# A change to a kernel

A Trainium2 kernel in raw Bass. Each change is traced through the code before it is run; then its result is given, and at the end why.

## The inputs

From the reference program:

~~~python
D_MODEL = 1024
BATCH = 1
SEQ = 256
DEPTH = 1
HEAD_DIM = 64
GRID_W = 64
NA_HEADS = 8
NA_WIN_ROWS = 8
NA_WIN_COLS = 16
NA_QCOL_BLOCK = 16
NA_KCOL_BLOCK = NA_QCOL_BLOCK + NA_WIN_COLS
DIL_CONFIGS = ((128, 1), (512, 4), (2048, 16))
DIL_HEADS_PER_GROUP = 4
DIL_N_GROUPS = len(DIL_CONFIGS)
DIL_QBLOCK = 64
ROT_DIM = HEAD_DIM // 4
ROPE_THETA = 500000.0
NA_WIDTH = NA_HEADS * HEAD_DIM
DIL_WIDTH = DIL_N_GROUPS * DIL_HEADS_PER_GROUP * HEAD_DIM
DIL_OUT_WIDTH = DIL_HEADS_PER_GROUP * HEAD_DIM
IN_WIDTH = 3 * NA_WIDTH + 3 * DIL_WIDTH + 2 * D_MODEL
PEER_HEADS = 8
PEER_NKEYS = 128
PEER_NEXPERTS = PEER_NKEYS * PEER_NKEYS
PEER_QDIM = 256
PEER_TOPK = 16
PEER_CHUNK = 256
PLE_DIM = 256
RMS_EPS = 1e-6
CHUNK = 64
Q_BLOCK = 128
MIX_WIDTH = D_MODEL
POOL_WIDTH = MIX_WIDTH // 2
POOL_WINDOWS = (2, 4, 8, 16)
POOL_GROUPS = len(POOL_WINDOWS)
POOL_GROUP_DIM = POOL_WIDTH // POOL_GROUPS
ATTN_WIDTH = MIX_WIDTH - POOL_WIDTH
DIFF_HEAD_DIM = 64
D_FF = 2816
EPS = 1e-6
def setup_inputs(seed=0):
    out = dict(first_inputs(seed))
    for name, value in second_inputs(seed + 1).items():
        if name != "x":
            out[name + "_2"] = value
    return out
def setup_inputs(seed=0):
    import zlib
    import numpy as np
    out = dict(_drawn_inputs(seed))
    spreads = {}
    factors = {'qk_norm_na': 3.072,
     'qk_norm_dil': 3.832,
     'norm_ple': 5.058,
     'lambda_q1_2': 2.919,
     'conv_b_2': 5.147,
     'pool_scale_2': 2.752,
     'attn_norm_g_2': 3.005,
     'norm_ffn_g_2': 3.534}
    for name, (base, spread) in spreads.items():
        noise = np.random.default_rng([zlib.crc32(name.encode()), seed]).standard_normal(out[name].shape)
        drawn = base * np.exp(spread * noise) if base else spread * noise
        out[name] = jnp.asarray(drawn.astype(out[name].dtype))
    for name, factor in factors.items():
        out[name] = (out[name] * factor).astype(out[name].dtype)
    return out
~~~

## The kernel

This version passes the check below. Parts that the changes do not touch are left out, as marked.

~~~python
import math
from contextlib import ExitStack
import numpy as np
import concourse.bass as bass
from concourse import mybir
T = 256
NEG = -1.0e30
ROT_D = 16
NE = 128
TG = 32
W = T - TG
GROUPS = 128 // TG
NRAW = 4
NSPL = 3
ROUTED = 48
LISTED = 28
BESIDE = 76
RMS_EPS = 1e-6
COLS = {}
_at = 0
for _n, _w in (("nmix", 8), ("nffn", 8), ("nple", 8), ("nmix2", 8), ("nffn2", 8), ("nfin", 8),
               ("qna", 1), ("kna", 1), ("qdil", 1), ("kdil", 1), ("psc", 4), ("ang", 4),
               ("cw0", 44), ("cw1", 44), ("cw2", 44), ("cb", 44), ("lam", 4),
               ("blk", 2), ("o1024", 1), ("o128", 1), ("one", 1), ("invf", 1)):
    COLS[_n] = (_at, _w)
    _at += _w
NCOL = _at
C0 = {}
_at = 0
for _n, _w in (("ident", 128), ("iota", 128), ("permd", 128), ("permr", 128), ("fold", TG)):
    C0[_n] = (_at, _w)
    _at += _w
NC0 = _at
C1 = {}
_at = 0
for _n, _w in (("mna", 64), ("cosd", 256), ("sind", 256), ("mg0", 512), ("mg1", 256), ("mg2", 256)):
    C1[_n] = (_at, _w)
    _at += _w
NC1 = _at
C2 = {}
_at = 0
for _n, _w in (("mdf", 384), ("mean", 1536)):
    C2[_n] = (_at, _w)
    _at += _w
NC2 = _at
DENSE = (("w_in", 8, 30), ("wbna", 4, 8), ("gd", 8, 8), ("wbdil", 2, 8), ("gn", 8, 8), ("wout", 8, 8), ("wq", 8, 16),
         ("wple", 2, 8), ("wpg", 8, 8), ("w_in2", 8, 16), ("wo2", 8, 8), ("wup", 8, 44), ("wdn", 22, 8))
SLOT0 = {}
_at = 0
for _n, _k, _m in DENSE:
    SLOT0[_n] = _at
    _at += _k * _m // 8
NDENSE = _at
def load_order():
    order = [("D", i) for i in range(SLOT0["wple"])]
    order += [("U", u) for u in range(NE)] + [("V", v) for v in range(NE)]
    order += [("D", i) for i in range(SLOT0["wple"], NDENSE)]
    return order
# ... lines 59 to 64 stand in the diff
    if n < EXPERT:
        return n in (1, 3, 5, 7, 9, 11, SLOT0["wout"] + 1, SLOT0["wout"] + 3, SLOT0["wq"] + 1, SLOT0["wq"] + 3)
    if AFTER <= n < SLOT0["wo2"] + 2 * NE:
        return n in (AFTER + 5, *(SLOT0["w_in2"] + 2 * NE + i for i in (1, 2, 3, 4)))
    return n % 2 == 1 and n >= AFTER
def peer_steps():
    u = 0
    while u < ROUTED:
        if u == ROUTED - 2:
            yield "turn", 0
        yield "u", u
        u += 1
    for m in range(W // 4):
        yield "g", m
        while (u - ROUTED) * (W // 4) < (m + 1) * BESIDE:
            yield "u", u
            u += 1
    ahead = 0
    while u < NE:
        if u >= NE - 4:
            yield "a", ahead
            ahead += 1
        yield "u", u
        u += 1
    for j in range(NE):
        while ahead < min(j + 4, NE):
            yield "a", ahead
            ahead += 1
        if j == NE // 2:
            yield "late", 0
        yield "v", j
def gather_slots():
    return {j * 107 // (TG - 1): j for j in range(TG)}
def first_steps():
    yield from (("pair", 0), ("lin", 2), ("qs", 0), ("qs", 1), ("lin", 3), ("qs", 2), ("lin", 4), ("qs", 3),
                ("lin", 5), ("qs", 4), ("lin", 6), ("tot", 0), ("qs", 5), ("lin", 7), ("qs", 6), ("va", 0), ("turn", 0),
                ("qs", 7), ("va", 1), ("stat", 0), ("va", 2), ("ft", 0), ("va", 3), ("fk", 0))
    for n in range(12):
        yield "ld", n
        yield "ev", n
        if n % 2 == 0 and n < 8:
            yield "sc", n // 2
        if n % 2 == 1 and 3 <= n <= 9:
            yield "tp", (n - 3) // 2
# ... lines 109 to 167 left out
    def at(self, *key):
        if self.dry and key not in self.value:
            return None, 0
        name, n = self.value[key]
        return self.sem(name), n
# ... lines 173 to 185 left out
    def wait_ge(self, sem, v):
        if v > 0 and self.seen.get(id(sem), 0) < v:
            self.seen[id(sem)] = v
            self.e.wait_ge(sem, v)
def build(nc, A):
# ... lines 191 to 201 left out
    with ctx:
        K = Count(lambda name: ctx.enter_context(nc.semaphore(name)))
        up, at, place = K.up, K.at, K.place
# ... lines 205 to 213 left out
        SPL = top_.take("SPL", NSPL * 2048, f32r)
# ... lines 215 to 224 left out
        RS = top_.take("RS", 256)
# ... lines 226 to 278 left out
        hrow, grow, erow = RS[:, 0:TG], RS[:, TG:2 * TG], RS[:, 2 * TG:3 * TG].bitcast(u32)
        ar = Arena()
        GB = ar.take("GB", NE * W).rearrange("p (i t) -> p i t", t=W)
        ar.close()
        ar = Arena()
        ar.take("before", ROUTED * W)
# ... lines 285 to 298 left out
        sel = ar.take("sel", 768).rearrange("p (b a n) -> p b a n", b=3, a=2)
# ... lines 300 to 354 left out
        def spl(n):
            at_ = (n % NSPL) * 2048
            return SPL[:, at_:at_ + 1024], SPL[:, at_ + 1024:at_ + 2048]
        ident = con("ident")
        ssq = bank(7)[:, 64:144].rearrange("p (a n) -> p a n", a=2)
        ssq2 = bank(7)[:, 64:72].rearrange("p (a n) -> p a n", a=2)
        RINGS = {"lin": (0, 1), "lin1": (0, 1, 2), "scr1": (3, 4, 5), "pv": (6,), "dtr": (2, 7, 3), "dsc": (4, 5, 3),
                 "va": (2, 6, 0, 1), "vd": (2, 0, 1, 6, 2, 6), "gn": (0, 1, 2, 6),
                 "out": (3, 4, 5), "scr": (2, 3), "fb": (2, 3, 0, 1),
                 "u": (5, 6, 4), "g": (2, 3, 0, 1), "lin4": (5, 6, 0, 1), "qk": (4, 5, 0, 1),
                 "nat": (4, 5, 0, 1), "turn": (7,), "head": (6,), "scr3": (2, 3, 6), "mean": (2, 3), "mean2": (6, 4),
                 "rs2": (6, 4, 5, 7), "wo": (0, 1, 4, 5), "end": (6,),
                 "ple": (2, 3, 5, 6), "pg": (0, 1, 4)}
        order = load_order()
        src = {"D": A["dense"], "U": A["eu"], "V": A["ev"]}
        GAINS = ("nmix", "nffn", "nple", "nmix2", "nffn2", "nfin")
        def bias_of(h, a):
            at_ = 384 * h + 128 * (1 - a)
            return bias[:, at_:at_ + 256]
        def probs_of(tag, i):
            return prob[i // 2 % 2][:, 512 * (i % 2):512 * (i % 2) + 512] if tag == "na" else prob[i % 2]
        def turned_of(tag, i):
            p = probT[i // 2 % 2][:, 512 * (i % 2):512 * (i % 2) + 512] if tag == "na" else probT[i % 2]
            return p.rearrange("p (c t) -> p c t", t=256)
        def qk_column(i):
            return (2 * (i // 2) + 8 * (i % 2)) if i < 8 else 2 * i
        def run(gen):
            for _ in gen:
                pass
        PLAIN = 22
        def walk(cur, nch, kch, split, evac, half=False, pair=False):
            for n in range(nch):
                for _ in range(kch):
                    cur[1] += 1
                    if cur[1] % 8 == 0:
                        if not (pair and n == 1):
                            split(cur[0] + NSPL)
                        if pair and n == 0:
                            split(cur[0] + NSPL + 1)
                        cur[0] += 1
                if half and n % 2 == 0:
                    continue
                evac(n)
                yield
        def walk_late(cur, split, evac):
            for n in range(8):
                evac(n)
# ... lines 402 to 411 stand in the diff
                    evac(n)
        def nothing(*_):
            pass
        def sp_program(e):
            w = Once(e)
            def issue(n):
                kind, j = order[n]
                if n >= NRAW:
                    w.wait_ge(*at("lo", n - NRAW))
                e.dma_start(raw(n), src[kind][j]).then_inc(*up(f"raw{n % NRAW}", ("raw", n), by=16))
            def load_x(i):
                s = slice(512 * i, 512 * i + 512)
                e.dma_start(XTt[:, s], A["xT"][:, s]).then_inc(*up(f"x{i}", ("xt", 0, 2 * i), ("xt", 0, 2 * i + 1), by=16))
            for n in range(NSLOT):
                if n == 1:
                    e.dma_start(CL, A["cols"]).then_inc(*up("cols", ("cols",), by=16))
                    load_x(0)
                    load_x(1)
                if n == 2:
                    load_x(2)
                    load_x(3)
                if n == 3:
                    e.dma_start(CC, A["c0"]).then_inc(*up("c0", ("c0",), by=16))
                if n == 4:
                    e.dma_start(c1[:, 0:576], A["c1"][:, 0:576]).then_inc(*up("c1", ("c1",), by=16))
                    e.dma_start(bsel[0:12, :], A["bsel"]).then_inc(*up("bsel", ("bsel",), by=16))
                if n in (5, 8):
                    k = n // 8
                    e.dma_start(bias[:, 1536 * k:1536 * k + 1536], A["nab"][:, 1536 * k:1536 * k + 1536]).then_inc(
                        *up("nab", ("nab", k), by=16))
                if n == 12:
                    e.dma_start(c1[:, 576:NC1], A["c1"][:, 576:NC1]).then_inc(*up("mg", ("mg",), by=16))
                if n == SLOT0["wq"] + NSPL + NRAW:
                    w.wait_ge(*at("xt", 1, 7))
                    w.wait_ge(*at("used", SLOT0["wq"] - 1))
                    e.dma_start(keysT.rearrange("p a n -> p (a n)"), A["keysT"]).then_inc(*up("keys", ("keys",), by=16))
                if n == EXPERT + NE + LATE + NSPL + NRAW:
                    w.wait_ge(*at("apart", LATE - 1))
                    e.dma_start(pF, A["pT"]).then_inc(*up("p", ("p",), by=16))
                    e.dma_start(c2, A["c2"]).then_inc(*up("c2", ("c2",), by=16))
                    e.dma_start(posi, A["pos"].partition_broadcast(128)).then_inc(*up("pos", ("pos",), by=16))
                    e.dma_start(poolw.rearrange("p g n -> p (g n)"), A["poolw"]).then_inc(*up("poolw", ("poolw",), by=16))
                issue(n)
            for i in range(4):
# ... lines 456 to 459 left out
        def pe_program(e):
# ... lines 461 to 704 left out
            for what, i in peer_steps():
# ... lines 706 to 719 left out
                elif what == "turn":
                    for a in range(2):
                        ps = take("scr", "t3", a)
                        w.wait_ge(*at("selected"))
# ... lines 724 to 726 left out
                elif what == "g":
                    ps = take("g", "g", i)
                    w.wait_ge(*at("weighed", i))
# ... lines 730 to 732 left out
                elif what == "v":
# ... lines 734 to 740 left out
                    if i == NE - 2:
# ... lines 742 to 745 left out
                    if i == NE - 1:
# ... lines 747 to 751 left out
                    for c in range(8):
                        for v, (hi, lo) in zip(vs, parts_v):
                            s = asp[v % 4]
                            t = mm3(bank((0, 1, 4, 7)[c // 2])[:, (c % 2) * 256:(c % 2) * 256 + W],
                                    (hi[:, c, :], lo[:, c, :]), (s[:, 0:W], s[:, 256:256 + W]),
                                    v == 0 and c % 2 == 0, v == NE - 1 and c % 2 == 1, True)
                        if i == NE - 1 and c % 2 == 1:
                            t.then_inc(*up("pe_expert", ("vsum", c // 2),
                                           *[("used", cur[0]), ("used", cur[0] - 1), ("v", i)] * (c == 7)))
                    if i < NE - 1:
# ... lines 762 to 882 left out
        def act_program(e):
            w = Once(e)
            cur = [0, 0]
            def split(n):
                if n >= NSLOT:
                    return
                w.wait_ge(*at("raw", n))
                if n >= NSPL:
                    w.wait_ge(*at("used", n - NSPL))
                e.activation(spl(n)[0], raw(n), ACT.Copy).then_inc(*up("act_high", ("hi", n)))
# ... lines 893 to 911 left out
            def step():
                split(cur[0] + NSPL)
# ... lines 914 to 1027 left out
            def square_x(j):
                def f(n):
                    if n == 0 and j > 1:
                        warm(ACT.Sqrt)
                    if j < 5:
                        if n == 0:
                            w.wait_ge(*at(*(("ev", "bdl", 7) if j == 1 else ("ev", "nat", 3, 1))))
                        if n < 7:
                            ps = psum("out" if j == 1 else "wo", n)[:, 0:256]
                            w.wait_ge(*at("xnew", j, n))
                            e.activation(HX[j][:, 0, n, :], ps, ACT.Copy, scale=col(GAINS[j], n)).then_inc(
                                *up("act_norm", ("xhi", j, n)))
                            e.activation(XT[:, n, :], ps, ACT.Copy).then_inc(*up("act_x", ("xt", j, n)))
                            e.activation(HF[:, n, :], ps, ACT.Square).then_inc(*up("act_square", ("sq", j, n)))
                            return
                        gained(j, n)
                    square(j, n)
                    if j == 5:
                        e.activation(fin[:, n, :], XT[:, n, :], ACT.Copy, scale=col("nfin", n)).then_inc(
                            *up("act_norm", ("fin", n)))
                return f
            run(walk(cur, 8, 8, split, square_x(1), pair=True))
            def q_first(n):
                if n == 0:
                    std(1)
                if n < 8:
                    if n == 0:
                        w.wait_ge(*at("used", SLOT0["wout"] - 1))
                    normed(1, n)
            gq = walk(cur, 16, 8, split, q_first, pair=True)
            for n in range(17):
                next(gq, None)
                if n % 4 == 0 and n:
                    for a in range(2):
                        c4 = n // 4 - 1
                        w.wait_ge(*at("full", "sc", c4, a))
                        e.activation(Ssc[:, a, 4 * c4:4 * c4 + 4, :],
                                     psum("sc", c4, a).rearrange("p (c n) -> p c n", c=4),
                                     ACT.Copy).then_inc(*up("act_copy", ("ev", "sc", c4, a)))
            beside = gather_slots()
            def weighed(m):
                w.wait_ge(*at("marks", m))
                w.wait_ge(*at("ev", "t3", 1))
                for j in range(4):
                    q = e.activation(oh[m % 2][:, 1, j, :], oh[m % 2][:, 1, j, :], ACT.Copy,
                                     scale=T3f[:, 2, 4 * m + j:4 * m + j + 1])
# ... lines 1074 to 1079 stand in the diff
                    ps, t = psum("u", i)[:, 0:W], 4 * gates_before(i)
                    if t < W:
                        e.activation(GB[:, i, t:W], ps[:, t:W],
                                     ACT.Gelu).then_inc(*up("act_gelu", ("gelu", i), *[("ev", "u", i)] * (t == 0)))
                    if t:
                        e.activation(ps[:, 0:t], ps[:, 0:t], ACT.Gelu).then_inc(*up("act_gelu", ("gelu", i)))
                    if i == ROUTED - 12:
                        w.wait_ge(*at("shifted"))
                        e.activation(sel[:, 2], sel[:, 2], ACT.Exp).then_inc(*up("act_exp", ("expg",)))
                    if i == 6:
                        w.wait_ge(*at("hn", 1, 7))
                        e.activation(copies.rearrange("p c (g t) -> p c g t", g=GROUPS),
                                     HF[:, :, W:T].unsqueeze(2).to_broadcast([128, 8, GROUPS, TG]),
                                     ACT.Copy).then_inc(*up("act_copy", ("copies",)))
                    if i in (9, 10):
# ... lines 1095 to 1102 stand in the diff
                    if i >= 4:
                        w.wait_ge(*at("v", i - 4))
                    e.activation(asp[i % 4][:, 0:W], GB[:, i, :], ACT.Copy).then_inc(*up("act_part", ("ahi", i)))
                elif what == "v":
                    if i < NE - 2:
                        split(cur[0] + NSPL)
                    cur[0] += 1
                    if i - 1 in beside:
                        j = beside[i - 1]
                        w.wait_ge(*at("dot", j))
                        e.activation(hrow[:, j:j + 1], hrow[:, j:j + 1], ACT.Gelu).then_inc(*up("act_row", ("hgelu", j)))
                        w.wait_ge(*at("hgelu", j))
                        e.activation(hrow[:, j:j + 1], hrow[:, j:j + 1], ACT.Copy,
                                     scale=grow[:, j:j + 1]).then_inc(*up("act_row", ("hrow", j)))
                    if i == NE - 8:
                        warm(ACT.Sqrt)
                    if i == NE - 16:
                        for k, dst in enumerate((sinr, cosr)):
                            w.wait_ge(*at("angle", k))
                            e.activation(dst, dst, ACT.Sin).then_inc(*up("act_sin", ("sin", k)))
                elif what == "g":
                    n = slots_before(i)
                    w.wait_ge(*at("full", "g", i))
                    w.wait_ge(*at("ev", "t3", 1))
                    e.activation(GB[:, n:NE, 4 * i:4 * i + 4],
                                 psum("g", i).rearrange("p (t i) -> p i t", t=4)[:, n:NE, :],
                                 ACT.Copy).then_inc(*up("act_gates", ("stored", i)))
                    if i + 1 < W // 4:
                        weighed(i + 1)
            w.wait_ge(*at("used", EXPERT + NE - 1))
            for c in range(4):
                gained(2, c)
            split(AFTER + 1)
            split(AFTER + 2)
            for c in range(4, 8):
                gained(2, c)
            fl = walk(cur, 8, 2, split, nothing)
            for c in range(8):
                next(fl)
                if c >= 3:
                    square(2, c - 3)
            for c in range(5, 8):
                square(2, c)
            run(fl)
            def pgate(n):
                if n < 8:
                    w.wait_ge(*at("pgs", n))
                    e.activation(pg[:, n, :], pg[:, n, :], ACT.Sigmoid).then_inc(*up("act_copy", ("sig", n)))
                if n:
                    gained(3, n - 1)
                    square(3, n - 1)
                if n == 8:
                    warm(ACT.Sqrt)
            std(2, ("bank7", 3))
            warm(ACT.Sigmoid)
            run(walk(cur, 8, 8, split, pgate, pair=True))
            pgate(8)
            def raw2(n):
                w.wait_ge(*at("full", "qk2", n))
                e.activation(qk2[:, n, :], psum("qk2", n)[:, 0:256], ACT.Copy).then_inc(*up("act_copy", ("raw2", n)))
            def by_token2(pair):
                by_token("nat", pair, (v2 if pair < 2 else pN)[:, :, (pair % 2) * 256:(pair % 2) * 256 + 256], rT, "ev", "rT")
            def mean(g):
                w.wait_ge(*at("full", "mean", g))
                e.activation(dT[:, g, :], psum("mean", g)[:, 0:256], ACT.Copy).then_inc(*up("act_copy", ("ev", "mean", g)))
            def pool_high(g):
                w.wait_ge(*at("full", "pl", g))
                e.activation(mixT[:, 0, g, :], psum("pl", g)[:, 0:256], ACT.Copy, scale=col("psc", g)).then_inc(
                    *up("act_high", ("plhi", g)))
            def head_high(h):
                w.wait_ge(*at("headed", h))
# ... lines 1174 to 1202 left out
                    w.wait_ge(*at("full", "dt", i))
                    if i >= 2:
                        w.wait_ge(*at("weighted2", i - 2))
                    e.activation(sb3[i % 2], psum("dt", i)[:, 0:384], ACT.Copy).then_inc(*up("act_copy", ("ev", "dt", i)))
                elif what == "nat" and i < 7:
                    step()
                    if i % 2:
                        by_token2(i // 2)
                elif what == "pv":
                    w.wait_ge(*at("full", "dp", i))
                    e.activation(osb[:, i, :], psum("dp", i)[:, 0:256], ACT.Copy).then_inc(*up("act_copy", ("osb", i)))
                    e.activation(osq[i], psum("dp", i)[:, 0:256], ACT.Square).then_inc(
                        *up("act_square", ("osq", i), ("ev", "dp", i)))
                elif what == "mean":
                    mean(i)
                elif what == "heads":
                    w.wait_ge(*at("rs2a"))
                    w.wait_ge(*at("eps"))
                    e.activation(rs2[:, 3], rs2[:, 2], ACT.Sqrt, bias=SM[:, 63:64]).then_inc(*up("act_norm", ("rs2b",)))
            by_token2(3)
            head_high(0)
            head_high(1)
            step()
            head_high(2)
            mean(2)
            head_high(3)
            mean(3)
            for g in range(4):
                pool_high(g)
            run(walk(cur, 8, 8, split, square_x(4), pair=True))
            def up_evac(n):
                f = n // 2
                uv = ub[f % 3].rearrange("p (j t) -> p j t", j=2)
                pv = psum("up", f).rearrange("p (j t) -> p j t", j=2)
                w.wait_ge(*at("full", "up", f))
                if n < PLAIN:
                    w.wait_ge(*at("scaled", f))
                if f >= 3:
                    w.wait_ge(*at("act", f - 3))
                for j in range(2):
                    c = f + 22 * j
                    t = e.activation(uv[:, j, :], pv[:, j, :], ACT.Identity, scale=col("cw2", c), bias=col("cb", c))
                t.then_inc(*up("act_conv", ("conv0", f)))
# ... lines 1246 to 1252 stand in the diff
                e.activation(actT[:, 0, f, :], uv[:, 0, :], ACT.Copy).then_inc(*up("act_conv", ("acthi", f)))
                if 1 <= f < 9:
                    normed(4, f - 1)
            step()
            step()
            std(4, ("bank7", 5))
# ... lines 1259 to 1266 stand in the diff
            w = Once(e)
            cur = [0, 0]
            def split(n):
                if n < NSLOT and low_on_dve(n):
                    hi, lo = spl(n)
                    w.wait_ge(*at("hi", n))
                    e.tensor_tensor(lo, raw(n), hi.bitcast(f32), ALU.subtract).then_inc(*up("dve_low", ("lo", n)))
            def low_of(hi, lo, x, *keys):
                return e.tensor_tensor(lo, x, hi.bitcast(f32), ALU.subtract).then_inc(*up("dve_part", *keys))
            def parts(hi, lo, x, *keys):
                e.tensor_copy(hi, x).then_inc(*up("dve_part", ("phi", *keys[0])))
                w.wait_ge(*at("phi", *keys[0]))
                return low_of(hi, lo, x, *keys)
            def rstd(j):
                w.wait_ge(*at("std", j))
                e.reciprocal(RS, RS).then_inc(*up("dve_norm", ("rstd", j)))
                w.wait_ge(*at("rstd", j))
            def normed(j, c):
                e.scalar_tensor_tensor(HF[:, c, :], XT[:, c, :], col(GAINS[j], c), RS, ALU.mult,
                                       ALU.mult).then_inc(*up("dve_norm", ("hn", j, c)))
            def low(j, c):
                w.wait_ge(*at("hhi", j, c))
                e.tensor_tensor(HS[:, 1, c, :], HF[:, c, :], HS[:, 0, c, :].bitcast(f32),
                                ALU.subtract).then_inc(*up("dve_norm", ("hlo", j, c)))
            def gained(j, c):
                w.wait_ge(*at("xhi", j, c))
                w.wait_ge(*at("cols"))
                e.scalar_tensor_tensor(HX[j][:, 1, c, :], XT[:, c, :], col(GAINS[j], c), HX[j][:, 0, c, :].bitcast(f32),
                                       ALU.mult, ALU.subtract).then_inc(*up("dve_norm", ("xlo", j, c)))
            def sum_up(j, c):
                last = 7 if j < 5 else 6
                acc = bank(7 if j else 5)[:, 256:512]
                w.wait_ge(*at("sq", j, c))
                if c == 0:
                    if j:
                        w.wait_ge(*at("bank7", j))
                    e.tensor_copy(acc, HF[:, 0, :]).then_inc(*up("dve_norm", ("acc", j, 0)))
                else:
                    w.wait_ge(*at("acc", j, c - 1))
                    e.tensor_tensor(acc if c < last else HF[:, 0, :], acc, HF[:, c, :], ALU.add).then_inc(
                        *up("dve_norm", ("acc", j, c) if c < last else ("sqsum", j)))
            def scaled(tag, n, dst, j):
                w.wait_ge(*at("full", tag, n))
# ... lines 1310 to 1319 left out
            def step():
                split(cur[0] + NSPL)
# ... lines 1322 to 1492 left out
            def last_residual(n):
# ... lines 1494 to 1546 left out
            def route():
# ... lines 1548 to 1604 left out
                for a in range(2):
                    e.tensor_tensor(g_[:, a], g_[:, a], ssum[:, 1, a].unsqueeze(2).to_broadcast([128, 8, 16]),
                                    ALU.mult).then_inc(*up("dve_pick", ("selected",)))
# ... lines 1608 to 1613 left out
            def chosen():
                for g in range(GROUPS):
                    c = slice(TG * g, TG * g + TG)
                    r = slice(TG * g, TG * g + TG)
                    e.scalar_tensor_tensor(erow[r, 0:TG], sel[128 - TG:128, 1, 1, c], 128.0, sel[128 - TG:128, 0, 1, c],
                                           ALU.mult, ALU.add).then_inc(*up("dve_pick", ("erow",)))
                    e.tensor_copy(grow[r, :], sel[128 - TG:128, 2, 1, c]).then_inc(*up("dve_pick", ("grow",)))
# ... lines 1621 to 1625 left out
                                psum("g", m).rearrange("p (t i) -> p i t", t=4)[:, 0:n, :],
                                ALU.mult).then_inc(*up("dve_gated", ("gated4", m), ("ev", "g", m)))
            def angles():
                two_pi = 2.0 * math.pi
                p1 = 6.28125
                p2 = math.floor((two_pi - p1) * 2.0 ** 18) / 2.0 ** 18
                p3 = two_pi - p1 - p2
                magic = 12582912.0
                pi_ = 3.1415925
                w.wait_ge(*at("pos"))
                e.tensor_copy(posf, posi).then_inc(*up("dve_angle", ("posf",)))
                yield
                w.wait_ge(*at("posf"))
                e.tensor_scalar(ang, posf, con("invf"), None, ALU.mult).then_inc(*up("dve_angle", ("ang",)))
                yield
                w.wait_ge(*at("ang"))
                for k, (dst, quarter) in enumerate(((sinr, 0.0), (cosr, 0.25))):
                    e.tensor_scalar(kq, ang, 1.0 / two_pi, quarter, ALU.mult, ALU.add).then_inc(*up("dve_angle", ("kq0", k)))
                    yield
                    w.wait_ge(*at("kq0", k))
                    e.tensor_scalar(kq, kq, magic, None, ALU.add).then_inc(*up("dve_angle", ("kq1", k)))
                    yield
                    w.wait_ge(*at("kq1", k))
                    e.tensor_scalar(kq, kq, magic, None, ALU.subtract).then_inc(*up("dve_angle", ("kq2", k)))
                    yield
                    w.wait_ge(*at("kq2", k))
                    e.scalar_tensor_tensor(dst, kq, -p1, ang, ALU.mult, ALU.add).then_inc(*up("dve_angle", ("kq3", k)))
                    yield
                    w.wait_ge(*at("kq3", k))
                    e.scalar_tensor_tensor(dst, kq, -p2, dst, ALU.mult, ALU.add).then_inc(*up("dve_angle", ("kq4", k)))
                    yield
                    w.wait_ge(*at("kq4", k))
                    e.scalar_tensor_tensor(dst, kq, -p3, dst, ALU.mult, ALU.add).then_inc(*up("dve_angle", ("kq5", k)))
                    yield
                    w.wait_ge(*at("kq5", k))
                    if quarter:
                        e.tensor_scalar(dst, dst, math.pi / 2, None, ALU.add).then_inc(*up("dve_angle", ("kq6", k)))
                        yield
                        w.wait_ge(*at("kq6", k))
                    e.tensor_scalar(dst, dst, pi_, -pi_, ALU.min, ALU.max).then_inc(*up("dve_angle", ("angle", k)))
                    yield
            routing, turning, beside = route(), angles(), gather_slots()
            for _ in range(4):
                next(routing)
# ... lines 1670 to 1677 stand in the diff
                                      psum("t3", a)[:, 0:384].rearrange("p (b t) -> p b t", b=3)).then_inc(
                            *up("dve_turn", ("ev", "t3", a)))
# ... lines 1680 to 1685 stand in the diff
                    cur[0] += 1
                    if i >= LISTED - NSPL and (i - LISTED + NSPL) % 3 != 1:
                        next(routing, None)
                    t = 4 * gates_before(i)
                    if t:
                        w.wait_ge(*at("gelu", i))
                        w.wait_ge(*at("stored", t // 4 - 1))
                        e.tensor_tensor(GB[:, i, 0:t], GB[:, i, 0:t], psum("u", i)[:, 0:t],
                                        ALU.mult).then_inc(*up("dve_gated", ("ev", "u", i)))
                elif what == "v":
                    if i < NE - 2:
                        split(cur[0] + NSPL)
                    cur[0] += 1
                    if i in beside:
                        j = beside[i]
                        w.wait_ge(*at("urow", j))
                        w.wait_ge(*at("ev", "xrow", 1))
                        u_ = urow[j % 2]
                        e.scalar_tensor_tensor(u_, u_, 1.0, xrow, ALU.mult, ALU.mult,
                                               accum_out=hrow[:, j:j + 1]).then_inc(*up("dve_row", ("dot", j)))
                    if i - 2 in beside:
                        j = beside[i - 2]
                        w.wait_ge(*at("vrow", j))
                        w.wait_ge(*at("hrow", j))
                        if j == 0:
                            t = e.tensor_scalar(yrow, vrow[0], hrow[:, 0:1], None, ALU.mult)
                        else:
                            w.wait_ge(*at("yrow", j - 1))
                            t = e.scalar_tensor_tensor(yrow, vrow[j % 2], hrow[:, j:j + 1], yrow, ALU.mult, ALU.add)
                        t.then_inc(*up("dve_row", ("yrow", j)))
                    if i >= NE // 2:
                        next(turning, None)
                elif what == "g":
                    if i < W // 4 - 2:
                        marks(i + 2)
                    if i:
                        gated(i - 1)
                    if i == W // 4 - 1:
                        gated(i)
                elif what == "a":
                    w.wait_ge(*at("ahi", i))
                    low_of(asp[i % 4][:, 0:W], asp[i % 4][:, 256:256 + W], GB[:, i, :], ("apart", i))
                elif what == "late":
# ... lines 1729 to 1774 left out
            walk_late(cur, lambda n: split(n) if n < SLOT0["w_in2"] + 2 * NE + 2 else None, pg_add)
# ... lines 1776 to 1779 left out
            split(SLOT0["w_in2"] + 2 * NE + 2)
# ... lines 1781 to 1840 left out
                    w.wait_ge(*at("rs2b"))
                    e.reciprocal(rs2[:, 4], rs2[:, 3]).then_inc(*up("dve_head", ("rs2c",)))
                    w.wait_ge(*at("rs2c"))
                    e.scalar_tensor_tensor(rs2[:, 4], rs2[:, 4], 1.0 - LAM0, rs2[:, 0], ALU.mult,
                                           ALU.mult).then_inc(*up("dve_head", ("rs2",)))
            def headed(h):
                w.wait_ge(*at("full", "rs2", h))
                w.wait_ge(*at("osb", h))
                ps = psum("rs2", h)[:, 0:256]
                e.scalar_tensor_tensor(ps, osb[:, h, :], col("ang", h), ps, ALU.mult, ALU.mult).then_inc(
                    *up("dve_head", ("headed", h)))
            def head_low(h):
                w.wait_ge(*at("mixhi", h))
                low_of(mixT[:, 0, 4 + h, :], mixT[:, 1, 4 + h, :], psum("rs2", h)[:, 0:256], ("mix", 4 + h), ("ev", "rs2", h),
                       *[("bank7", 4)] * (h == 3))
            headed(0)
            for h in range(4):
                if h < 3:
                    headed(h + 1)
                head_low(h)
            for g in range(4):
                w.wait_ge(*at("plhi", g))
                e.scalar_tensor_tensor(mixT[:, 1, g, :], psum("pl", g)[:, 0:256], col("psc", g),
                                       mixT[:, 0, g, :].bitcast(f32), ALU.mult, ALU.subtract).then_inc(
                    *up("dve_part", ("mix", g), ("ev", "pl", g)))
            walk_late(cur, split, residual("wo", 4))
            def act_low(f):
                w.wait_ge(*at("acthi", f))
                low_of(actT[:, 0, f, :], actT[:, 1, f, :], ub[f % 3][:, 0:256], ("act", f))
            for f in range(22):
                uv = ub[f % 3].rearrange("p (j t) -> p j t", j=2)
                pv = psum("up", f).rearrange("p (j t) -> p j t", j=2)
                if f == 0:
                    split(cur[0] + NSPL)
                    split(cur[0] + NSPL + 1)
                    rstd(4)
                if 2 * f < PLAIN:
                    w.wait_ge(*at("full", "up", f))
                    e.tensor_tensor(pv, pv, RS.unsqueeze(1).to_broadcast([128, 2, 256]),
                                    ALU.mult).then_inc(*up("dve_conv", ("scaled", f)))
                if f:
                    act_low(f - 1)
                for _ in range(2):
                    if f < 21:
# ... lines 1885 to 1890 stand in the diff
                    e.scalar_tensor_tensor(uv[:, j, 1:256], pv[:, j, 0:255], col("cw1", c), uv[:, j, 1:256], ALU.mult,
                                           ALU.add).then_inc(*up("dve_conv", ("conv1", f, j)))
                    w.wait_ge(*at("conv1", f, j))
                    e.scalar_tensor_tensor(uv[:, j, 2:256], pv[:, j, 0:254], col("cw0", c), uv[:, j, 2:256], ALU.mult,
                                           ALU.add).then_inc(*up("dve_conv", ("conv", f, j), *[("ev", "up", f)] * j))
                w.wait_ge(*at("silu", f))
# ... lines 1897 to 1903 stand in the diff
                w.wait_ge(*at("fin", c + 1))
                w.wait_ge(*at("full", "end"))
                e.tensor_tensor(HF[:, c:c + 2, :], fin[:, c:c + 2, :],
                                psum("end")[:, 0:256].unsqueeze(1).to_broadcast([128, 2, 256]), ALU.mult).then_inc(
                    *up("dve_norm", ("hn", 5, c + 1)))
        def pool_program(e):
            w = Once(e)
            cur = [0, 0]
            def split(n):
                if n < NSLOT and not low_on_dve(n):
                    hi, lo = spl(n)
                    w.wait_ge(*at("hi", n))
                    e.tensor_tensor(lo, raw(n), hi.bitcast(f32), ALU.subtract).then_inc(*up("pool_low", ("lo", n)))
            for n in range(NSPL):
                split(n)
            def biased(h):
                w.wait_ge(*at("c1"))
                w.wait_ge(*at("nab", h // 4))
                b = bias[:, 384 * h:384 * h + 384].rearrange("p (r c) -> p r c", r=6)
                e.tensor_tensor(b, b, c1v["mna"].unsqueeze(1).to_broadcast([128, 6, 64]), ALU.add).then_inc(
                    *up("pool_bias", ("biased", h)))
            for what, i in first_steps():
                if what in ("pair", "lin", "va", "sp", "vd", "bna", "gd", "bdl", "gn"):
                    for _ in range(2 if what == "pair" else 1):
                        split(cur[0] + NSPL)
                        cur[0] += 1
                        cur[1] += 8
                    if what == "lin" and i >= 4:
                        biased(i - 4)
                    elif what == "va":
                        biased(4 + i)
            run(walk(cur, 8, 8, split, nothing, pair=True))
            run(walk(cur, 16, 8, split, nothing, pair=True))
            def gather(j):
                rows_ = bass.IndirectOffsetOnAxis(ap=erow[:, j:j + 1], axis=0)
                if j >= 2:
                    w.wait_ge(*at("dot", j - 2))
                e.indirect_dma_start(urow[j % 2], None, A["er"], rows_).then_inc(*up(f"urow{j % 2}", ("urow", j), by=16))
                if j >= 2:
                    w.wait_ge(*at("yrow", j - 2))
                e.indirect_dma_start(vrow[j % 2], None, A["ev"].rearrange("a b c -> (a b) c"), rows_).then_inc(
                    *up(f"vrow{j % 2}", ("vrow", j), by=16))
            for what, i in peer_steps():
                if what in "uv":
                    split(cur[0] + NSPL)
                    cur[0] += 1
                if (what, i) == ("u", ROUTED + 12):
                    w.wait_ge(*at("erow"))
                    gather(0)
                if (what, i) == ("v", 0):
                    w.wait_ge(*at("used", EXPERT + NE - 1))
# ... lines 1955 to 1973 left out
            walk_down(cur, split, nothing)
# ... lines 1975 to 2130 left out
~~~

## The check

Each version is built for the chip and then run in the instruction-level simulator with its race detector on. The run must end, and the outputs must be finite and agree with the reference within bounds. A version can fail by a data race, a semaphore race, a deadlock, NaN or inf, wrong values, a read of memory that it has not written, or a refusal by the build. The simulator fills memory that was never written with NaN and refuses most reads of bytes that still belong to an earlier tile.

## Change 1, to the kernel above

~~~diff
--- before.py
+++ after.py
@@ -59,6 +59,7 @@
 NSLOT = len(load_order())
 EXPERT = SLOT0["wple"]
 AFTER = EXPERT + 2 * NE
+DOWN = SLOT0["wdn"] + 2 * NE
 def low_on_dve(n):
     if EXPERT + LISTED <= n < AFTER + 4:
         return True
@@ -402,10 +403,10 @@
                 split(cur[0] + n + NSPL)
             cur[0] += 8
             cur[1] += 64
-        def walk_down(cur, split, evac, done=-1):
+        def walk_down(cur, split, evac, done=()):
             for b, (n, kk) in enumerate(down_blocks()):
                 if b % 8 == 7:
-                    if cur[0] + NSPL != done:
+                    if cur[0] + NSPL not in done:
                         split(cur[0] + NSPL)
                     cur[0] += 1
                 if kk == 21:
@@ -1074,6 +1075,8 @@
                 q.then_inc(*up("act_weigh", ("weighed", m)))
             for what, i in peer_steps():
                 if what == "u":
+                    if i == ROUTED - 1:
+                        weighed(0)
                     split(cur[0] + NSPL)
                     cur[0] += 1
                     w.wait_ge(*at("full", "u", i))
@@ -1095,8 +1098,6 @@
                         w.wait_ge(*at("full", "xrow", i - 9))
                         e.activation(xrow[:, 512 * (i - 9):512 * (i - 9) + 512], psum("xrow", i - 9),
                                      ACT.Copy).then_inc(*up("act_copy", ("ev", "xrow", i - 9)))
-                    if i == ROUTED - 1:
-                        weighed(0)
                 elif what == "a":
                     w.wait_ge(*at("gated4", W // 4 - 1))
                     w.wait_ge(*at("ev", "u", i))
@@ -1246,7 +1247,7 @@
                 if f < 21:
                     step()
                 else:
-                    split(cur[0] + NSPL)
+                    split(DOWN + 4)
                 w.wait_ge(*at("conv", f, 0))
                 e.activation(uv[:, 0, :], uv[:, 0, :], ACT.Silu).then_inc(*up("act_conv", ("silu", f)))
                 w.wait_ge(*at("gated", f))
@@ -1259,8 +1260,10 @@
             for f in range(22):
                 if f < 21:
                     step()
+                else:
+                    split(DOWN + 3)
                 up_evac(2 * f + 1)
-            walk_down(cur, split, square_x(5), cur[0] + NSPL)
+            walk_down(cur, split, square_x(5), (DOWN + 3, DOWN + 4))
             w.wait_ge(*at("sums", 5, 7))
             e.activation(rsF[:, 0:2], bank(7)[:, 0:2], ACT.Sqrt, bias=SM[:, 63:64]).then_inc(*up("act_norm", ("std", 5)))
         def dve_program(e):
@@ -1670,8 +1673,6 @@
             for what, i in peer_steps():
                 if what == "turn":
                     run(routing)
-                    w.wait_ge(*at("selected"))
-                    chosen()
                     for a in range(2):
                         w.wait_ge(*at("full", "t3", a))
                         e.tensor_copy(T3f[:, :, a * 128:a * 128 + 128],
@@ -1680,6 +1681,8 @@
                     w.wait_ge(*at("ev", "t3", 1))
                     w.wait_ge(*at("full", "xrow", 1))
                     marks(0)
+                    w.wait_ge(*at("selected"))
+                    chosen()
                     marks(1)
                 elif what == "u":
                     split(cur[0] + NSPL)
@@ -1885,6 +1888,8 @@
                         split(cur[0] + 2 + NSPL)
                     cur[0] += 1
                     cur[1] += 8
+                if f == 21:
+                    split(DOWN + 3)
                 w.wait_ge(*at("conv0", f))
                 for j in range(2):
                     c = f + 22 * j
@@ -1897,7 +1902,7 @@
                 w.wait_ge(*at("conv", f, 1))
                 e.tensor_tensor(uv[:, 0, :], uv[:, 0, :], uv[:, 1, :], ALU.mult).then_inc(*up("dve_conv", ("gated", f)))
             act_low(21)
-            walk_down(cur, split, last_residual)
+            walk_down(cur, split, last_residual, (DOWN + 3,))
             w.wait_ge(*at("std", 5))
             e.reciprocal(rsF[:, 2:4], rsF[:, 0:2]).then_inc(*up("dve_norm", ("rsF",)))
             for c in range(0, 8, 2):
~~~

### Trace

**Step 1. The hunks in order.**
1. Adds `DOWN = SLOT0["wdn"] + 2 * NE`.
2. `walk_down`: `done` becomes a tuple, tested with `not in`.
3. and 4. ACT: `weighed(0)` moves from the end of step u 47 to its start. Touches `oh[0]`, `T3f`, semaphores `marks` and `weighed`.
5. and 6. ACT: at f = 21 `split(DOWN + 3)` runs before `up_evac(43)` and `split(DOWN + 4)` inside it; `walk_down` skips both.
7. and 8. DVE, step "turn": the wait on `selected` and `chosen()` move from before the `T3f` copies to between `marks(0)` and `marks(1)`. Touches `sel`, `erow`, `grow`.
9. and 10. DVE: `split(DOWN + 3)` at f = 21; `walk_down` skips it.

**Step 2. Slot numbers.** Slots per dense weight, k·m/8, are 30, 4, 8, 2, 8, 8, 16, 2, 8, 16, 8, 44, 22. So `EXPERT` = 76, `wup` starts at 110 and `wdn` at 154. With 256 expert slots in front, `wup` is 366..409, `AFTER` = 332, `DOWN` = 410 and `NSLOT` = 432. `low_on_dve(413)` is true (odd, past 358) and `low_on_dve(414)` is false, so GpSimd owns the low part of 414.

**Step 3. Is each slot split exactly once on ACT?** Taking `step()` as one split and one advance (its second line is left out), two steps precede the loop and two follow per f below 21, 44 in all. That takes `cur` from 366 to 410 and the splits from 369 to 412. Then 413 and 414 follow by name. In `walk_down` the first two trips compute 413 and 414, both in the tuple; the third gives 415. No gap and no repeat.

**Step 4. The same on DVE.** At f = 0 it names 369 and 370, then 371 onward; at f = 20 `cur` is 406 and 407, giving 411 and 412. At f = 21 `cur` advances to 410 without a split, and the new line names 413. `walk_down` skips 413 and continues at 414 (a no-op) and 415. GpSimd's printed call uses the default `()`, so it handles 414 in its usual place.

**Step 5. Can the early splits deadlock?** `split(413)` on ACT waits for raw 413 and `used` 410. Raw 413 needs `lo` 409, issued by DVE at f = 19. `used` 410 needs the first eight down blocks. DVE waits on `hi` 413 only after `act_low(20)`, because `if f: act_low(f-1)` stands above it, so `act` 0..20 are available without f = 21. `split(414)` waits for `used` 411, sixteen blocks, before SiLU 21. Slots 410, 411 and 412 already have their parts issued. `down_blocks()` and the PE's bank claims are left out; a block of kk = 21 among the first sixteen, or the bank of up 21 among the first eight, would close a cycle, but nothing printed shows one. This stays a residual risk.

**Step 6. `weighed(0)` earlier: can ACT stall for ever?** It waits for `marks(0)`, which DVE reaches in "turn", yielded before u 46. That needs both `t3` transposes, which the PE does after u 45, and the route, whose Exp was issued on ACT at i = 36. ACT has already issued Gelu 45 and 46, so the three-bank "u" ring keeps moving: u 47 needs only the bank of u 44. The low part of slot 123 (u 47) was made by DVE at i = 44, before "turn". No cycle appears.

**Step 7. `chosen()` later: is its output still in time?** GpSimd waits on `erow` before `gather(0)` at u 60. ACT first reads `grow` in the "v" steps, behind `dot`, which depends on the gather. DVE runs `chosen` before `marks(1)`, which ACT awaits at g 0. The consumers remain ordered.

**Step 8. Who overwrites the bytes that `chosen()` reads?** It reads `sel[128 - TG:128, 0..2, 1, c]`. `GB` is taken first in an arena of NE·W = 28672 floats. After `ar.close()` a new `Arena()` begins with `ar.take("before", ROUTED * W)`, reserving 10752 floats, exactly the rows 0..47 that the first 48 Gelus fill. Scratch taken behind "before" lies on GB rows 48 and up until it passes the end of GB. `sel` is taken from `ar` a few lines later. Its exact offset is in left-out lines, so the overlap is inferred.

Supporting evidence is in ACT's "g" branch. It stores into `GB[:, n:NE, 4*i:4*i+4]` behind `w.wait_ge(*at("ev", "t3", 1))`, though that copy reads no `T3f`. Such a wait makes sense as protection for scratch under GB that the turn still reads.

**Step 9. Which wait orders that store against `chosen()`?** In the old order DVE ran `chosen()`, then the `T3f` copies incrementing `ev t3`, then `marks(0)`. Either wait therefore covered `chosen()`, since VectorE is a FIFO queue and the increment comes at completion of a later instruction.

Now DVE runs: copies (`ev t3 0`, `ev t3 1`), `marks(0)`, wait `selected`, `chosen()`, `marks(1)`. ACT at u 47 runs `weighed(0)` behind `marks(0)` and `ev t3 1`, then Gelu 47. The PE runs u 47, then g 0 behind `weighed(0)`, in bank 2 of ring (2, 3, 0, 1), which `ev t3 0` released. ACT at g 0 waits for `full g 0` and `ev t3 1`, then writes columns 0:4 of GB rows from `slots_before(0)`, which at that point should be 48, up to 127. Every wait on this path was satisfied before `chosen()` in DVE order.

**Step 10. Does any other edge close it?** `weighed(1)` waits on `marks(1)`, which follows `chosen()`, but it stands after the g 0 store. ACT's split of 126 at u 47 waits for raw 126, hence `lo` 122 (DVE step 43), and for `used` 123, whose operand `lo` 123 also precedes the turn. The DVE steps after `chosen()` make `lo` 125 and 126, which g 0 does not need. No edge leads from `chosen()` to the store.

**Step 11. Do the bytes meet?** The read windows are floats 128..255, 384..511 and 640..767 of `sel`, on partitions 96..127. GB rows start every 224 floats, and the store covers four floats of each on all partitions. For most offsets of `sel` a row start falls in a window. The Trainium skill's overview calls unsynchronised access by two engines a real hazard, because each runs its own instruction stream.

**Step 12. Weighing.** The tail hunks count out correctly; the unseen block order is a lesser risk. The strongest fault is the moved `chosen()`: its reads of `sel` lose the ordering that `ev t3` and `marks(0)` gave, and ACT's first gate store can overwrite them. The race detector should report this before any wrong expert index or gate appears in the output. The forecast is a data race, with doubt from the unprinted offset of `sel`.

Verdict before the run: it fails with a data race (chance of passing: 30 in 100).

### Result

The version failed with a data race.

~~~text
RaceCondition: Single-core race (core 0)
WRITE(GB) without proper synchronization with prior op READ(sel) which is DVE instruction #591, but this WRITE is only synchronized with DVE instructions through #590.
Prior Instruction I-16096 : DVE TensorScalarPtr wait:S[s_dve_pick]>=35 out=[dt.uint32@RS_set+64:[[256, 32], [1, 32]]] in=[dt.float32@sel_set+74112:[[768, 32], [1, 32]], 128, dt.float32@sel_set+73856:[[768, 32], [1, 32]]] op0=AluOpType.mult reverse0=False op1=AluOpType.add reverse1=False apply_transpose=False is_tensor_scalar_addr=False is_scalar_tensor_tensor=True is_tensor_tensor_scan=False negate_second_output=False  update:S[s_dve_pick]++1
Current Instruction I-12820 : ACT Activation wait:S[s_pe_gate]>=1 out=[dt.float32@GB_set+10752:[[28672, 128], [224, 80], [1, 4]]] in=[dt.float32@PS_set+1072:[[4096, 128], [1, 80], [128, 4]], 0, 1, 0] func=ActivationFunctionType.Copy  update:S[s_act_gates]++1
~~~

## Trying a fix

Step 9 found it: the WRITE(GB) is ACT's gate store from row 48 (10752 = 48·224). It is covered through DVE #590, while `chosen()` first reads `sel` at #591. ACT must wait for its last read, whose increment is `grow`; waiting there keeps `marks(0)` early.

~~~diff
--- before.py
+++ after.py
@@ -1126,4 +1126,5 @@
                     w.wait_ge(*at("full", "g", i))
                     w.wait_ge(*at("ev", "t3", 1))
+                    w.wait_ge(*at("grow"))
                     e.activation(GB[:, n:NE, 4 * i:4 * i + 4],
                                  psum("g", i).rearrange("p (t i) -> p i t", t=4)[:, n:NE, :],
~~~

The last `grow` copy ends all eight DVE reads of `sel`, so every ACT store and later Gelu follows them. DVE reaches `chosen()` without needing g 0, so the wait should close no cycle. It rests on `at` returning the last count of a repeated key, as its use for `selected` suggests. The larger risk is hidden: `split(DOWN + 4)` needs sixteen down blocks before SiLU 21, and their order is unprinted. That leaves moderate doubt. Chance of passing: 82 in 100.

The patched version passed the check.

The run bears out that the wait on `grow` restores the missing order, and that no cycle closes in the simulator; the patched version was not run on a chip. The patch cures the fault. It gives up any overlap of the first gate store with `chosen()`. Putting `chosen()` ahead of `marks(0)` would also order it, but would hold `weighed(0)` behind it. No hunk was tested alone.

## Why change 1 failed

When two engines touch the same bytes and at least one of them writes, the later access must be ordered behind the earlier one, by a wait or a chain of waits that reaches past it. The rule comes from the message, and the overview page agrees. In the passing kernel `chosen()` stood before the copies that increment `("ev", "t3", a)`, so ACT's existing wait covered its reads. On a chip a store that lands early could corrupt the expert index of the gathered tokens; not run.

The trace in hindsight. The cause was reached. Steps 8 to 10 decided it and hold: the overlap, the lost ordering, and the absence of another edge.

Step 8 inferred the overlap from left-out offsets, and step 9 guessed `slots_before(0)` as 48. The message settles both: it sets a write of `GB` against a read of `sel`, the store starts at 10752 and has 80 rows, and its source, 1072 = 1024 + 48, is bank 2 from row 48. Step 3 rested on the unseen end of `step()`.

The result of the failing version does not settle step 5's doubt about the block order. The patched version keeps those hunks and passes, so in the simulator no cycle closes.

To carry over. When a read of scratch that shares space with a later buffer moves behind an instruction whose semaphore guarded it, list every write into that buffer and check that its waits still reach past the read's new place in its queue.
